# A change to a kernel

A Trainium2 kernel in raw Bass. Each change is traced through the code before it is run; then its result is given, and at the end why.

## The inputs

From the reference program:

~~~python
D_MODEL = 1024
BATCH = 1
SEQ = 512
DEPTH = 1
CTX_LEN = 256
GRID_W = 64
HEAD_DIM = 128
N_Q_HEADS = D_MODEL // HEAD_DIM
N_KV_HEADS = N_Q_HEADS // 4
GQA_GROUP = N_Q_HEADS // N_KV_HEADS
ROPE_AXIS_DIM = HEAD_DIM // 2
ROPE_THETA = 10000.0
Q_BLOCK = 128
CONV_DIM = D_MODEL
CONV_WIDTH = 31
PEER_HEADS = 8
PEER_N_KEYS = 128
PEER_EXPERTS = PEER_N_KEYS * PEER_N_KEYS
PEER_TOPK = 16
PEER_KEY_DIM = 256
PEER_HALF = PEER_KEY_DIM // 2
PEER_CHUNK = 128
N_MOD = 6
EPS = 1e-6
Q_W = N_Q_HEADS * HEAD_DIM
KV_W = N_KV_HEADS * HEAD_DIM
IN_SPLITS = (Q_W, Q_W + KV_W, Q_W + 2 * KV_W, Q_W + 2 * KV_W + 2 * CONV_DIM, Q_W + 2 * KV_W + 2 * CONV_DIM + D_MODEL)
IN_W = IN_SPLITS[-1] + D_MODEL
N_MIXERS = 4
HEAD_DIM_2 = 64
N_Q_HEADS_2 = D_MODEL // HEAD_DIM_2
N_KV_HEADS_2 = 4
GQA_GROUP_2 = N_Q_HEADS_2 // N_KV_HEADS_2
ATTN_Q_DIM = N_Q_HEADS_2 * HEAD_DIM_2
ATTN_KV_DIM = N_KV_HEADS_2 * HEAD_DIM_2
ATTN_IN_DIM = ATTN_Q_DIM + 2 * ATTN_KV_DIM
SWA_WINDOW = 128
def setup_inputs(seed=0):
    out = dict(first_inputs(seed))
    for name, value in second_inputs(seed + 1).items():
        if name != "x":
            out[name + "_2"] = value
    return out
def setup_inputs(seed=0):
    import zlib
    import numpy as np
    out = dict(_drawn_inputs(seed))
    spreads = {}
    factors = {'ctx': 4.949,
     'b_mod': 3.969,
     'norm1_g': 2.966,
     'q_norm_g': 8.0,
     'k_norm_g': 8.0,
     'conv_b': 8.0,
     'conv_ln_g': 3.062,
     'conv_ln_b': 8.0,
     'norm_mix_2': 5.83,
     'norm_ffn_2': 4.054,
     'swa_sinks_2': 30.808}
    for name, (base, spread) in spreads.items():
        noise = np.random.default_rng([zlib.crc32(name.encode()), seed]).standard_normal(out[name].shape)
        drawn = base * np.exp(spread * noise) if base else spread * noise
        out[name] = __import__('jax').numpy.asarray(drawn.astype(out[name].dtype))
    for name, factor in factors.items():
        out[name] = (out[name] * factor).astype(out[name].dtype)
    return out
~~~

## The kernel

This version passes the check below. Parts that the changes do not touch are left out, as marked.

~~~python
from contextlib import ExitStack
import concourse.bass as bass
from concourse import mybir
F32 = mybir.dt.float32
F32R = mybir.dt.float32r
BF16 = mybir.dt.bfloat16
U32 = mybir.dt.uint32
ACT = mybir.ActivationFunctionType
ALU = mybir.AluOpType
AX = mybir.AxisListType
P = 128
D = 1024
KT = D // P
T = 512
# ... lines 15 to 25 left out
NK = 128
NH2, HD2 = 16, 64
FF = 2816
FT = FF // P
EPS = 1e-6
MOD_N = 6 * KT
# ... lines 32 to 35 left out
U = MOD1
# ... lines 37 to 40 left out
CO = GC + KT
WO = CO + KT
WQ = WO + KT
EU = WQ + HP
EV = EU + NK
SW = EV + NK
SO = SW + 12
GU = SO + KT
# ... lines 49 to 51 left out
RAW = RAW_SLOTS
SPLIT = 2
BANKS = 4
SWB = (0, 2, 3, 1, 0, 2, 3, 3, 3, 3, 3, 3)
# ... lines 56 to 60 left out
PICKS = PH * TOPK
VS = 8
AHEAD = 28
# ... lines 64 to 69 stand in the diff
                  ("conv_b", KT), ("ln_g", KT), ("ln_b", KT), ("q_g", 1), ("k_g", 1), ("mix", KT), ("ffn", KT),
                  ("final2", KT), ("c", 2 * KT), ("sinks", NH2), ("slopes", NH2), ("ident", P), ("ones", P),
                  ("perm", P), ("iota", P), ("zero", 1)):
# ... lines 73 to 122 left out
A_BIAS = A_S2 + 6 * 1024
# ... lines 124 to 126 left out
def build(nc, panels, mod2_d, small, xT_d, ctxT_d, rope_d, keys_d, dist_d, w_d, ge_d, out):
    with ExitStack() as ctx:
        def sb(name, shape, dt=F32):
            return ctx.enter_context(nc.sbuf_tensor(name, shape, dt))
        def sem(name):
            return ctx.enter_context(nc.semaphore(name))
        x = sb("x", [P, KT, T])
        raw = sb("raw", [P, RAW, D])
        whi = sb("whi", [P, SPLIT, D], F32R)
        wlo = sb("wlo", [P, SPLIT, D], F32R)
        a_hi = sb("a_hi", [P, KT, T], F32R)
        a_lo = sb("a_lo", [P, KT, T], F32R)
        b_hi = sb("b_hi", [P, KT, T], F32R)
        b_lo = sb("b_lo", [P, KT, T], F32R)
        sm = sb("sm", [P, SMALL_N])
        mod = sb("mod", [P, MOD_N, 2])
        gs1 = sb("gs1", [P, KT])
        gs1c = sb("gs1c", [P, KT])
        gs2 = sb("gs2", [P, KT])
# ... lines 146 to 149 left out
        sq = sb("sq", [P, 2, T])
        rstd = sb("rstd", [P, T])
        nt = sb("nt", [P, 2, T])
        ar = sb("ar", [P, ARENA])
        ps = ctx.enter_context(nc.psum_tensor("ps", [P, 8, T], F32))
# ... lines 155 to 164 left out
        def col(name, i=0, n=1):
            at = SMALL[name][0] + i
            return sm[:, at:at + n]
        ident, ones, perm = col("ident", 0, P), col("ones", 0, P), col("perm", 0, P)
        f32 = lambda ap: ap.bitcast(F32)
        def sems(names):
            return [sem(n) for n in names.split()]
        landed = [sem(f"landed{i}") for i in range(RAW)]
        hi_ready = sem("hi_ready")
        lo_ready = sem("lo_ready")
        used = sem("used")
        bank_done = sem("bank_done")
        bank_free = sem("bank_free")
        small_in, x_in, ctx_in, rope_in, keys_in, dist_in, out_written = sems(
            "small_in x_in ctx_in rope_in keys_in dist_in out_written")
        mod_in = [sem(f"mod_in{i}") for i in range(3)]
        mod2_in = [sem(f"mod2_in{i}") for i in range(4)]
# ... lines 182 to 188 stand in the diff
        ksq, kstat, krt, krstd, kn, krot, kcos, ksin, k_done = sems("ksq kstat krt krstd kn krot kcos ksin k_done")
        qn_ready, qscale = sems("qn_ready qscale")
        v_feat_ready, v_turned, v_done = sems("v_feat_ready v_turned v_done")
        sc_ready, top_ready, mx_ready, p_ready, rs_ready, pn_ready, pt_ready, pt_done, pv_ready, ohi_ready, o_ready = sems(
            "sc_ready top_ready mx_ready p_ready rs_ready pn_ready pt_ready pt_done pv_ready ohi_ready o_ready")
        cv_sum, cv_stat, cv_xc, cv_sq, cv_used, cv_rt, cv_t, cv_act, cv_hi, cv_ready = sems(
            "cv_sum cv_stat cv_xc cv_sq cv_used cv_rt cv_t cv_act cv_hi cv_ready")
        mhi_ready, m_ready = sems("mhi_ready m_ready")
        qk_ready, s_ready, s_done, soft_d, soft_e, picks, pick_ready = sems(
            "qk_ready s_ready s_done soft_d soft_e picks pick_ready")
        zeros_ready, zero_out = sems("zeros_ready zero_out")
# ... lines 200 to 209 left out
        gs_ready, up_ready, act_done, dhi_ready, dlo_ready, y2_done, out_done = sems("gs_ready up_ready act_done dhi_ready dlo_ready y2_done out_done")
# ... lines 211 to 252 left out
        bias = area(A_BIAS, NH2, 256)
        p2T = area(A_PT2, 6, 512)
        hid = area(A_FF, FT, T)
        rstd1 = area(A_R1, T)
        gain3, root3 = gs1, gs1c
        def mod2_bank(n):
# ... lines 259 to 264 stand in the diff
            return g - U if g < EV else g - U - NK
        ROUNDS = 1 + (MOD_RING - MOD1) // RAW
        block = ctx.enter_context(nc.Block())
        @block.sync
        def _(sp):
            sp.dma_start(sm[:, :], small).then_inc(small_in, 16)
            def load(g, u):
                sp.dma_start(raw[:, u, :], panels[g]).then_inc(landed[u], 16)
            def load_dyn(i, g0, u):
                sp.wait_ge(lo_ready, i * 4 + (g0 + u - RAW + 1 - U))
# ... lines 275 to 303 left out
            for n in range(ZEROS):
                rows_ = slice(n * NK // ZEROS, (n + 1) * NK // ZEROS)
                sp.dma_start(w_d[rows_, :, 0:ND].rearrange("i j t -> j i t"),
                             rstd[:, 0:ND].unsqueeze(1).to_broadcast([P, NK // ZEROS, ND])).then_inc(zero_out, 16)
# ... lines 308 to 310 left out
            def load_mod2(n, slot):
                sp.dma_start(mod2_ring[:, slot, :], mod2_d[bass.ds(n, 1)].rearrange("a p n -> (a p) n")).then_inc(mod2_in[slot], 16)
            sp.wait_ge(o_ready, NH + 2)
            for n in range(RAW):
                load_mod2(n, n)
            def next_mod2(pair):
# ... lines 317 to 323 stand in the diff
                    next_mod2(pair_at[n])
            for u in range(4):
                load_dyn(0, WQ, u)
# ... lines 327 to 333 stand in the diff
                    load_dyn(i, WQ, u)
            def load_wg(i, u):
                sp.dma_start(w_ring[:, u, 0:ND], w_d[bass.ds(i * 4 + u, 1), :, 0:ND].rearrange("a p n -> (a p) n")).then_inc(wg_in[u], 16)
                sp.dma_start(ge_ring[:, u, 0:ND], ge_d[bass.ds(i * 4 + u, 1), :, 0:ND].rearrange("a p n -> (a p) n")).then_inc(wg_in[u], 16)
            for done in scattered:
                sp.wait_ge(done, 16 * PH * TOPK)
            for u in range(4):
                sp.wait_ge(ge_out[u], 16)
# ... lines 342 to 366 left out
        def _(pe):
            def panel(g, u, bank, hi, lo, free, ready=None, each=None):
                pe.wait_ge(lo_ready, g + (1 - U))
                pe.wait_ge(bank_free, free)
                for k in range(KT):
                    if ready:
                        pe.wait_ge(ready[0], ready[1] + k + 1)
                    w_h = whi[:, u % SPLIT, k * P:(k + 1) * P]
                    w_l = wlo[:, u % SPLIT, k * P:(k + 1) * P]
                    pe.matmul(bank, w_h, hi[:, k, :], start=(k == 0), stop=False)
                    pe.matmul(bank, w_h, lo[:, k, :], start=False, stop=False)
                    last = pe.matmul(bank, w_l, hi[:, k, :], start=False, stop=(k == KT - 1))
                    if k == KT - 1:
# ... lines 380 to 404 stand in the diff
                        if not (ready and two and u < 2):
                            panel(i * 4 + (first + u), u, ps[:, banks[u], :], hi, lo, i * 4 + (r_of(first) + u + 1), ready if u == 0 else None,
                                  each if u == 0 else None)
                        elif u == 0:
                            two_panels(first, hi, lo, r_of(first) + 1, ready)
                        if after:
                            after(i, u)
                    if after:
                        after(i, 4)
                four(0, ready, each)
                if count > 4:
                    with pe.Fori(1, count // 4) as i:
                        four(i)
            def norm_stat(n, k, src_width=T, bank=4):
                pe.wait_ge(sq_ready, n * KT + k + 1)
                pe.matmul(ps[:, bank, 0:src_width], ones, sq[:, k % 2, 0:src_width], start=(k == 0),
                          stop=(k == KT - 1)).then_inc(sq_used, 1)
            def norm_stats(n, src_width=T, bank=4):
                for k in range(KT):
                    norm_stat(n, k, src_width, bank)
            def norm_total(n, acc, bank=4):
                pe.wait_ge(sq_used, n * KT + KT - 1)
                pe.matmul(ps[:, bank, :], ones, acc, start=True, stop=False)
                pe.wait_ge(sq_ready, n * KT + KT)
                pe.matmul(ps[:, bank, :], ones, sq[:, (KT - 1) % 2, :], start=False, stop=True).then_inc(sq_used, 1)
            def split3(bank, wu, k, hi, lo, first, last):
                w_h = whi[:, wu % SPLIT, k * P:(k + 1) * P]
                w_l = wlo[:, wu % SPLIT, k * P:(k + 1) * P]
                pe.matmul(bank, w_h, hi, start=first, stop=False)
                pe.matmul(bank, w_h, lo, start=False, stop=False)
                return pe.matmul(bank, w_l, hi, start=False, stop=last)
# ... lines 436 to 442 left out
            def turn_rows(g):
                at, bank = 2 * (g % 2), g // 2 * RAW
# ... lines 445 to 590 left out
            with pe.Fori(0, 2 * KT // 4) as i:
                for u in range(4):
                    hi, lo = (a_hi, a_lo) if u % 2 == 0 else (b_hi, b_lo)
# ... lines 594 to 604 left out
            for k in range(KT):
                pe.wait_ge(cv_sq, k + 1)
                pe.matmul(ps[:, 5, :], ones, sq[:, k % 2, :], start=(k == 0), stop=(k == KT - 1)).then_inc(cv_used, 1)
            for k in range(3, KT):
                gate_panel(k)
            def mod2_sums(q):
                pe.wait_ge(folds2, (q + 1) * 2 * KT)
                for n in range(4 * q, 4 * q + 4):
                    pe.matmul(ps[:, mod2_bank(n), n:n + 1], fold2[:, n % 8, :], ones[:, 0:1], start=True, stop=True).then_inc(summed2, 1)
            mod2_sums(0)
            for k in range(KT):
# ... lines 616 to 626 stand in the diff
                if isinstance(i, int) and u == 3:
                    mod2_sums(7)
                for v in ((u - 1,) if 0 < u < 4 else (3,) if u == 4 else ()):
# ... lines 630 to 634 left out
                    elif v == 3:
                        pe.wait_ge(mod_done, 7)
# ... lines 637 to 642 left out
            def rows(g, u, n, split, hi, lo, free=None, last=False, cols=T, rest=None, slot=None):
# ... lines 644 to 647 left out
                for d in (4, 5, 6, 7, 0, 1, 2, 3) if first else range(KT):
                    if first and d < 4:
                        pe.wait_ge(bank_free, free + d + 1)
                    w_h = whi[:, u % SPLIT, d * P:(d + 1) * P]
                    w_l = wlo[:, u % SPLIT, d * P:(d + 1) * P]
# ... lines 653 to 665 left out
            for u in range(4):
                rows(EV + u, u, u, zlo_ready, a_hi, a_lo, None if u else r_of(EU) + NK, cols=ND)
            with pe.Fori(1, NK // 4 - 1) as i:
                for u in range(4):
                    rows(i * 4 + (EV + u), u, i * 4 + u, zlo_ready, a_hi, a_lo, cols=ND)
            for u in range(4):
                n = NK - 4 + u
                last = n == NK - 1
                rows(EV + n, u, n, zlo_ready, a_hi, a_lo, last=last, cols=ND, rest=sparse_rows if last else None, slot=z_slot(n))
# ... lines 675 to 682 stand in the diff
                    last = pe.transpose(ps[:, bank, s * P:(s + 1) * P], v2_feat_sb[:, u, s * P:(s + 1) * P], ident)
                last.then_inc(v2_turned, 1)
            groups = [(b, kt, half) for kt in range(2) for b in reversed(range(TT)) for half in range(2)]
            def swa_scores(m):
                b, kt, half = groups[2 * m]
# ... lines 688 to 696 left out
            def swa_turn(n):
                b, kt, half = groups[n]
# ... lines 699 to 706 left out
            def swa_values(m):
                b, kt, half = groups[2 * m]
# ... lines 709 to 726 left out
            def out_half(u, half):
                if half == 0:
                    pe.wait_ge(lo_ready, SO + u + (1 - U))
                    pe.wait_ge(bank_free, r_of(SO) + u + 1)
# ... lines 731 to 734 left out
                for k in range(4 * half, 4 * half + 4):
                    last = split3(ps[:, 4 + u, :], u, k, b_hi[:, k, :], b_lo[:, k, :], k == 0, k == KT - 1)
                if half:
                    last.then_inc(used, 1)
            swa_panel(0)
# ... lines 740 to 753 stand in the diff
            swa_scores(1)
            swa_panel(8)
            swa_turn(0)
# ... lines 757 to 792 left out
            out_half(0, 1)
            out_half(1, 1)
            for k in range(2, KT):
# ... lines 796 to 803 stand in the diff
                for u in range(4):
                    rows(i * 4 + (DN + u), u, i * 4 + u, dlo_ready, b_hi, b_lo)
            for u in range(FT % 4):
# ... lines 807 to 813 stand in the diff
                act.wait_ge(landed[u % RAW], (g // 4 + ROUNDS) * 16 if i is None else i)
                act.wait_ge(used, g - SPLIT + 1)
                act.activation(whi[:, u % SPLIT, :], raw[:, u % RAW, :], ACT.Copy).then_inc(hi_ready, 1)
            def hi_next(i, first, u):
                hi(i * 4 + (first + u + 1), first + u + 1, (i + ((first + u + 1) // 4 + ROUNDS)) * 16)
            def step(i, first, u):
                hi_next(i, first, u)
                act.wait_ge(used, i * 4 + (first + u + 1))
            def norm_sq_tile(n, k, src, width=T):
                if n or k >= 2:
                    act.wait_ge(sq_used, n * KT + k - 1)
                act.activation(sq[:, k % 2, 0:width], src[:, k, 0:width], ACT.Square).then_inc(sq_ready, 1)
            def sum_sq_tile(n, k, acc):
                if k >= 3:
                    act.wait_ge(sq_used, n * KT + k - 1)
                act.activation(sq[:, k % 2, :] if k else acc, x[:, k, :], ACT.Square).then_inc(sq_ready, 1)
            def norm_root(n, rt, bank=4):
                act.wait_ge(sq_used, (n + 1) * KT)
                act.activation(rt, ps[:, bank, :], ACT.Sqrt, bias=EPS, scale=1.0 / D).then_inc(rt_ready, 1)
            def norm_sq(n, src, width=T, rt=rstd[:, :], tiles=range(KT), made=None):
                for k in tiles:
                    if made:
                        act.wait_ge(made, k + 1)
                    norm_sq_tile(n, k, src, width)
                act.wait_ge(sq_used, (n + 1) * KT)
                act.activation(rt, ps[:, 4, 0:width], ACT.Sqrt, bias=EPS, scale=1.0 / D).then_inc(rt_ready, 1)
# ... lines 840 to 842 left out
            def norm_hi(n, dst, shift):
                for k in range(KT):
                    norm_hi_tile(n, k, dst, shift)
# ... lines 846 to 1013 left out
            def merged_hi(k):
                act.wait_ge(pair_done, KT + k + 1)
                act.activation(a_hi[:, k, :], merged[:, k, :], ACT.Copy).then_inc(mhi_ready, 1)
            for k in range(KT):
                hi_next(k // 4, CO, k % 4)
                if k:
                    merged_hi(k - 1)
            merged_hi(KT - 1)
            def only_panels(first, count):
# ... lines 1023 to 1040 stand in the diff
                    hi_next(n // 4, WQ, u)
                act.wait_ge(used, WQ + n + 1)
                act.activation(q_key[:, u % 2, :], ps[:, u, :], ACT.Copy).then_inc(bank_free, 1)
                act.wait_ge(bank_free, 4 + r_of(WQ) + n + 1)
                act.sem_inc(qk_ready, 1)
            def gelu(i, s, between=None):
                u, later = s % 4, s // 4
                hi(i * 8 + (EU + s + 1), EU + s + 1, (i * 2 + (later + (EU + u + 1) // 4 + ROUNDS)) * 16)
                if between:
                    between()
                act.wait_ge(used, i * 8 + (EU + s + 1))
# ... lines 1052 to 1095 left out
            for u in range(4):
                if u < 3:
                    z_hi(NK // 4 - 1, u + 1)
                hi_next(NK // 4 - 1, EV, u)
            act.wait_ge(fold_s, 1)
            for k in range(KT):
                act.wait_ge(y_done, k + 1)
# ... lines 1103 to 1119 stand in the diff
                    act.activation(bias[:, h, :], dist[:, 0, :], ACT.Copy, scale=col("slopes", h)).then_inc(bias_ready, 1)
            def swa_panel_hi(p):
                hi_next((p - 5) // 4, SW + 4, (p - 5) % 4)
            groups = [(b, kt, half) for kt in range(2) for b in reversed(range(TT)) for half in range(2)]
            def swa_exp(n):
# ... lines 1125 to 1127 left out
                for r in range(4):
                    act.activation(s2[:, n % 6, r * 256 + at:(r + 1) * 256], s2[:, n % 6, r * 256 + at:(r + 1) * 256], ACT.Exp,
                                   bias=tiny[:, o + 4 + r:o + 5 + r], accum_out=tiny[:, o + 8 + r:o + 9 + r]).then_inc(e2, 1)
# ... lines 1131 to 1138 left out
            def swa_hi(m):
                b, kt, half = groups[2 * m]
# ... lines 1141 to 1189 left out
            swa_out(13)
            swa_hi(6)
            swa_out(14)
# ... lines 1193 to 1201 stand in the diff
                    wide_hi(k - 1)
            wide_hi(KT - 1)
            def gate_up(i, first=False):
# ... lines 1205 to 1211 stand in the diff
                            act.wait_ge(act_done, i * 2 + (u // 2 - 1))
                        act.activation(sq[:, u // 2, :], nt[:, u // 2, :], ACT.Silu).then_inc(gate_ready, 1)
            gate_up(0, True)
            with act.Fori(1, 2 * FT // 4 - 1) as i:
                gate_up(i)
            def hid_hi(i, u):
                n = i * 4 + u
                if not isinstance(n, int) or n >= 4:
                    act.wait_ge(used, n + (DN - 4 + 1))
# ... lines 1221 to 1226 left out
            act.wait_ge(act_done, FT)
            for u in range(4):
                if u == 3:
                    hid_hi(0, 4)
                hi_next(0, DN, u)
            with act.Fori(1, FT // 4) as i:
                for u in range(4):
                    hid_hi(i, u + 1)
# ... lines 1235 to 1241 stand in the diff
                dve.wait_ge(hi_ready, g + (1 - U))
                dve.tensor_tensor(wlo[:, u % SPLIT, :], raw[:, u % RAW, :], f32(whi[:, u % SPLIT, :]), ALU.subtract).then_inc(lo_ready, 1)
            def lo_next(i, first, u):
                lo(i * 4 + (first + u + 1), u + 1)
            def done(i, first, u):
                dve.wait_ge(used, i * 4 + (first + u + 1))
            def step(i, first, u):
                lo_next(i, first, u)
                dve.wait_ge(used, i * 4 + (first + u + 1))
            def norm_rstd(n, r=rstd[:, :]):
                dve.wait_ge(rt_ready, n + 1)
                dve.reciprocal(r, r).then_inc(rstd_ready, 1)
                dve.wait_ge(rstd_ready, n + 1)
            def norm_apply(m, src, gain, shift, hi_, lo_, width=T, r=rstd[:, :], middle=None):
                def low(k):
                    dve.wait_ge(nhi_ready, m * KT + k + 1)
                    dve.scalar_tensor_tensor(lo_[:, k, 0:width], nt[:, k % 2, 0:width], shift(k), f32(hi_[:, k, 0:width]),
                                             ALU.add, ALU.subtract).then_inc(h_ready, 1)
                for k in range(KT):
                    if middle and k == KT // 2:
                        middle()
                    if k >= 2:
                        low(k - 2)
                        dve.wait_ge(h_ready, m * KT + k - 1)
                    elif m:
                        dve.wait_ge(h_ready, m * KT)
                    dve.scalar_tensor_tensor(nt[:, k % 2, 0:width], src[:, k, 0:width], gain(k), r,
                                             ALU.mult, ALU.mult).then_inc(nt_ready, 1)
                low(KT - 2)
                low(KT - 1)
            def add_sq(n, k, acc):
                dve.wait_ge(sq_ready, n * KT + k + 1)
                if k >= 2:
                    dve.wait_ge(sq_used, n * KT + k)
                dve.tensor_tensor(acc, acc, sq[:, k % 2, :], ALU.add).then_inc(sq_used, 2 if k == 1 else 1)
# ... lines 1277 to 1501 left out
            def fold_half(q, half):
                pair = 2 * q + half
                if half == 0 and q >= 2:
                    dve.wait_ge(summed2, 4 * (q - 1))
                for n in range(2 * pair, 2 * pair + 2):
                    dve.wait_ge(mod2_in[n % RAW], (q + 1) * 16)
                at, ring = q % 2 * 4 + 2 * half, 2 * half
                fold([(fold2[:, at:at + 2, :], mod2_ring[:, ring:ring + 2, :], 0)], folds2, pair * KT)
# ... lines 1510 to 1540 left out
            dve.wait_ge(bank_free, r_of(CO) + BANKS)
            for k in range(KT):
                if k < KT - 1:
                    lo(CO + k + 2, k + 2)
                dve.wait_ge(used, CO + k + 1)
                dve.tensor_tensor(nt[:, k % 2, :], gate_c[:, k, :], ps[:, k % 4, :], ALU.mult).then_inc(co_mul, 1)
                dve.wait_ge(co_mul, KT + k + 1)
                dve.sem_inc(bank_free, 1)
                dve.tensor_tensor(merged[:, k, :], merged[:, k, :], nt[:, k % 2, :], ALU.add).then_inc(pair_done, 1)
                if k:
# ... lines 1551 to 1556 stand in the diff
                dve.wait_ge(summed2, first + count)
                dve.tensor_tensor(mod[:, MOD1 + first:MOD1 + first + count, 0], ps[:, mod2_bank(first), first:first + count],
                                  col("b_mod", MOD1 + first, count), ALU.add).then_inc(mod_done, 1)
            add_mod2(0, KT)
            dve.wait_ge(mod_done, 4)
            def add_to_x(first, count, gain, ready0, arrived):
                with dve.Fori(0, count // 4) as i:
                    for u in range(4):
# ... lines 1565 to 1567 left out
                        if gain is None:
                            dve.tensor_tensor(xn, ps[:, u, :], xn, ALU.add).then_inc(x_ready, 1)
                        else:
# ... lines 1571 to 1594 stand in the diff
            i1u = i1.bitcast(U32)
            HK = TT * TOPK
            lo_n, pick_n = [2], [0]
            def next_lo():
                m = lo_n[0]
                lo(WQ + m, m % 4)
# ... lines 1601 to 1611 left out
            def top16(src, rep, vals_, idx, before=None):
                made = [pick(dve.max(v[:, 0:8], s)) for v, s in zip(vals_, src)]
# ... lines 1614 to 1789 left out
            def await_bank(k, layer, first_of_next):
                if k < KT - 1:
                    dve.wait_ge(bank_done, layer * (KT - 1) + k + 1)
                else:
                    dve.wait_ge(used, first_of_next)
            def scaled_lo(m, k, gain):
                dve.wait_ge(nhi_ready, m * KT + k + 1)
                dve.scalar_tensor_tensor(a_lo[:, k, :], x[:, k, :], gain, f32(a_hi[:, k, :]), ALU.mult, ALU.subtract).then_inc(h_ready, 1)
            for k in range(KT):
# ... lines 1799 to 1806 stand in the diff
                dve.wait_ge(used, SW + p + 1)
                dve.tensor_tensor(k2[:, kt, :], ps[:, SWB[p], :], rstd[:, :], ALU.mult).then_inc(bank_free, 1)
            def value2(u, p):
                dve.wait_ge(used, SW + p + 1)
                dve.tensor_tensor(v2_feat_sb[:, u, :], ps[:, SWB[p], :], rstd[:, :], ALU.mult).then_inc(v2_feat, 1)
                dve.wait_ge(v2_feat, u + 1)
                dve.sem_inc(bank_free, 1)
            def value2_out(u, bank):
                dve.wait_ge(v2_turned, u + 1)
                dve.tensor_copy(v2[:, :, u * P:(u + 1) * P], ps[:, bank, :].rearrange("p (s n) -> p s n", n=P)).then_inc(v2_done, 1)
            def query2(n, p):
                dve.wait_ge(used, SW + p + 1)
                dve.scalar_tensor_tensor(q2[:, n, :], ps[:, SWB[p], :], HD2 ** -0.5, rstd[:, :], ALU.mult, ALU.mult).then_inc(bank_free, 1)
            def residual(first, count):
# ... lines 1821 to 1834 stand in the diff
            query2(1, 3)
            groups = [(b, kt, half) for kt in range(2) for b in reversed(range(TT)) for half in range(2)]
            def swa_bias(n):
                b, kt, half = groups[n]
# ... lines 1839 to 1863 left out
            def swa_lo(m):
                b, kt, half = groups[2 * m]
# ... lines 1866 to 1878 left out
            def pair_norm(m):
                swa_norm(2 * m)
                swa_norm(2 * m + 1)
# ... lines 1882 to 1888 stand in the diff
            key2(1, 6)
            swa_panel_lo(8)
            dve.wait_ge(fold_g, 3)
# ... lines 1892 to 1931 left out
            dve.wait_ge(y1_ready, KT)
            for k in range(KT):
                if k:
# ... lines 1935 to 1953 stand in the diff
                            dve.wait_ge(gate_ready, p + (2 * KT - 1))
                        dve.tensor_tensor(nt[:, u // 2, :], ps[:, u, :], rstd[:, :], ALU.mult).then_inc(gs_ready, 1)
                        dve.wait_ge(gs_ready, p + 1)
                        dve.sem_inc(bank_free, 1)
                    else:
                        at = slice(p, p + 1) if isinstance(p, int) else bass.ds(p, 1)
                        dve.tensor_tensor(hid[:, at, :], ps[:, u, :], rstd[:, :], ALU.mult).then_inc(up_ready, 1)
                        dve.wait_ge(up_ready, p + 1)
                        dve.sem_inc(bank_free, 1)
# ... lines 1963 to 1979 left out
            with dve.Fori(1, FT // 4) as i:
                for u in range(4):
                    hid_lo(i, u + 1)
                    lo_next(i, DN, u)
            hid_lo(FT // 4, 1)
            lo_next(FT // 4, DN, 0)
# ... lines 1986 to 1992 stand in the diff
        @block.gpsimd
        def _(pool):
            nc.gpsimd.memset(g_pad[:, :, 0:PAD], 0.0)
# ... lines 1996 to 2042 left out
def kernel(**inputs):
# ... lines 2044 to 2074 left out
    half, quarter = P // 2, P // 4
# ... lines 2076 to 2081 left out
        first = d % half < quarter
# ... lines 2083 to 2093 left out
        "ffn": tiles(a["norm_ffn_2"][0]), "final2": tiles(a["final_norm_2"]),
# ... lines 2095 to 2112 left out
~~~

## The check

Each version is built for the chip and then run in the instruction-level simulator with its race detector on. The run must end, and the outputs must be finite and agree with the reference within bounds. A version can fail by a data race, a semaphore race, a deadlock, NaN or inf, wrong values, a read of memory that it has not written, or a refusal by the build. The simulator fills memory that was never written with NaN and refuses most reads of bytes that still belong to an earlier tile.

## Change 1, to the kernel above

~~~diff
--- before.py
+++ after.py
@@ -64,6 +64,7 @@
 GE_SLOTS = 8
 PACE_AT = 22
 LAG = 3
+HT = T // 2
 SMALL = {}
 _at = 0
 for _name, _n in (("b_mod", MOD_N), ("norm1", KT), ("norm2", KT), ("final1", KT), ("conv_w", KT * TAPS),
@@ -182,7 +183,7 @@
         c_ready, folds2, summed2, mod_done, half_done, row_ready, cols_done = sems("c_ready folds2 summed2 mod_done half_done row_ready cols_done")
         sq_ready, sq_used, rt_ready, rstd_ready, nt_ready, nhi_ready, h_ready = sems(
             "sq_ready sq_used rt_ready rstd_ready nt_ready nhi_ready h_ready")
-        x_ready = sem("x_ready")
+        x_ready, wo_half_done = sems("x_ready wo_half_done")
         gate_ready, pair_done, co_mul = sems("gate_ready pair_done co_mul")
         pad_ready = sem("pad_ready")
         tap_done = [sem(f"tap{t}_done") for t in range(KT)]
@@ -259,6 +260,8 @@
             return 7 if n < KT or n >= MOD2A else 6
         def values_bank(m):
             return 2 if m < 3 else 2 + m % 2
+        def wo_bank(k, half):
+            return k - 1 if half else k % 4
         def z_slot(n):
             return KT - 1 if n == NK - 1 else n % 4
         def r_of(g):
@@ -317,7 +320,7 @@
                 sp.wait_ge(folds2, (pair - 1) * KT)
                 for n in range(2 * pair, 2 * pair + 2):
                     load_mod2(n, n % RAW)
-            pair_at = {3: 2, 4: 3, 8: 4, 9: 5, 11: 6, 12: 7, 13: 8, 14: 9, 19: 10, 20: 11, 21: 12, 22: 13, 23: 14, 24: 15}
+            pair_at = {3: 2, 4: 3, 8: 4, 9: 5, 11: 6, 12: 7, 13: 8, 14: 9, 17: 10, 18: 11, 20: 12, 21: 13, 22: 14, 24: 15}
             for n in range(2 * KT + 4):
                 load_dyn(0, GC + RAW + n, 0)
                 if n in pair_at:
@@ -327,7 +330,7 @@
                 if 2 * KT + 4 + u in pair_at:
                     next_mod2(pair_at[2 * KT + 4 + u])
             next_mod2(pair_at[2 * KT + 8])
-            sp.wait_ge(h_ready, 3 * KT)
+            sp.wait_ge(h_ready, 4 * KT)
             sp.dma_start(keys, keys_d).then_inc(keys_in, 16)
             with sp.Fori(1, (EV - WQ) // 4) as i:
                 for u in range(4):
@@ -380,25 +383,32 @@
                         last.then_inc(used, 1)
                     if each:
                         each(k)
+            def half_total(half):
+                cols = slice(half * HT, (half + 1) * HT)
+                pe.wait_ge(sq_used, 2 * KT + 6)
+                pe.matmul(ps[:, 4, cols], ones, rstd[:, cols], start=True, stop=False)
+                pe.wait_ge(sq_ready, (3 + half) * KT)
+                pe.matmul(ps[:, 4, cols], ones, sq[:, 0, cols], start=False, stop=False)
+                pe.matmul(ps[:, 4, cols], ones, sq[:, 1, cols], start=False, stop=True).then_inc(sq_used, 8 if half else 2)
             def two_panels(g, hi, lo, free, ready):
-                def tile(u, k):
-                    if k == 0:
+                def tile(u, k, half):
+                    cols = slice(half * HT, (half + 1) * HT)
+                    if k == 0 and half == 0:
                         pe.wait_ge(lo_ready, g + u + (1 - U))
                         pe.wait_ge(bank_free, free + u)
                     if u == 0:
-                        pe.wait_ge(ready[0], ready[1] + k + 1)
-                    w_h = whi[:, u, k * P:(k + 1) * P]
-                    w_l = wlo[:, u, k * P:(k + 1) * P]
-                    pe.matmul(ps[:, u, :], w_h, hi[:, k, :], start=(k == 0), stop=False)
-                    pe.matmul(ps[:, u, :], w_h, lo[:, k, :], start=False, stop=False)
-                    last = pe.matmul(ps[:, u, :], w_l, hi[:, k, :], start=False, stop=(k == KT - 1))
-                    if k == KT - 1:
+                        pe.wait_ge(ready[0], ready[1] + half * KT + k + 1)
+                    last = split3(ps[:, u, cols], u, k, hi[:, k, cols], lo[:, k, cols], k == 0, k == KT - 1)
+                    if k == KT - 1 and half:
                         last.then_inc(used, 1)
-                for s in range(KT + LAG):
-                    if s < KT:
-                        tile(0, s)
-                    if s >= LAG:
-                        tile(1, s - LAG)
+                for half in range(2):
+                    for s in range(KT + LAG):
+                        if s < KT:
+                            tile(0, s, half)
+                        if s >= LAG:
+                            tile(1, s - LAG, half)
+                        if half == 0 and s == 4:
+                            half_total(1)
             def strips(first, count, hi, lo, after=None, ready=None, banks=(0, 1, 2, 3), two=False, each=None):
                 def four(i, ready=None, each=None):
                     for u in range(4):
@@ -616,11 +626,25 @@
                 panel(CO + k, k % 4, ps[:, k % 4, :], b_hi, b_lo, r_of(CO) + k + 1, (cv_ready, 0) if k == 0 else None)
                 if k in (1, 3, 5):
                     mod2_sums((k + 1) // 2)
-            for k in range(KT):
+            def wo_half(k, half):
+                cols = slice(half * HT, (half + 1) * HT)
+                if half == 0:
+                    pe.wait_ge(lo_ready, WO + k + (1 - U))
+                    pe.wait_ge(bank_free, r_of(WO) + k + 1)
+                elif k == KT - 1:
+                    pe.wait_ge(mod_done, 5)
+                for d in range(KT):
+                    last = split3(ps[:, wo_bank(k, half), cols], k, d, a_hi[:, d, cols], a_lo[:, d, cols], d == 0, d == KT - 1)
+                    if d == 3 and k == KT - 2 and half:
+                        half_total(0)
+                last.then_inc(used if half else wo_half_done, 1)
+            for k in range(KT - 2):
                 panel(WO + k, k, ps[:, k % 4, :], a_hi, a_lo, r_of(WO) + k + 1, (m_ready, 0) if k == 0 else None)
                 if k in (3, 5):
                     mod2_sums((k + 5) // 2)
-            norm_total(2, rstd[:, :])
+            for half in range(2):
+                for k in (KT - 2, KT - 1):
+                    wo_half(k, half)
             pe.wait_ge(mod_done, 4)
             mod2_sums(6)
             def key_scores(i, u):
@@ -675,8 +699,8 @@
             pe.wait_ge(y_done, 2)
             def swa_panel(p):
                 first = p == 0
-                panel(SW + p, p % 4, ps[:, SWB[p], :], a_hi, a_lo, r_of(SW) + (p + 1 if p < 7 else p + 4), (h_ready, 3 * KT) if first else None,
-                      (lambda k: norm_stat(3, k, bank=1)) if first else None)
+                panel(SW + p, p % 4, ps[:, SWB[p], :], a_hi, a_lo, r_of(SW) + (p + 1 if p < 7 else p + 4), (h_ready, 4 * KT) if first else None,
+                      (lambda k: norm_stat(4, k, bank=1)) if first else None)
             def turn_v(u, bank):
                 pe.wait_ge(v2_feat, u + 1)
                 for s in range(TT):
@@ -740,14 +764,14 @@
             swa_panel(1)
             swa_panel(2)
             turn_v(0, 4)
-            pe.wait_ge(rt_ready, 4)
+            pe.wait_ge(rt_ready, 5)
             swa_panel(3)
             swa_panel(4)
-            norm_total(4, rstd1, bank=6)
+            norm_total(5, rstd1, bank=6)
             swa_panel(5)
             swa_panel(6)
             pe.wait_ge(v2_done, 1)
-            pe.wait_ge(rt_ready, 5)
+            pe.wait_ge(rt_ready, 6)
             pe.wait_ge(bank_free, r_of(SW) + 10)
             swa_scores(0)
             swa_panel(7)
@@ -796,8 +820,8 @@
                 panel(SO + k, k % 4, ps[:, 4 + k % 4, :], b_hi, b_lo, r_of(SO) + k + 1)
             def last_stat(i, u):
                 if isinstance(i, int) and u == 0:
-                    norm_total(5, rstd[:, :])
-            strips(GU, 2 * FT, a_hi, a_lo, last_stat, (h_ready, 4 * KT))
+                    norm_total(6, rstd[:, :])
+            strips(GU, 2 * FT, a_hi, a_lo, last_stat, (h_ready, 5 * KT))
             for u in range(4):
                 rows(DN + u, u, u, dlo_ready, b_hi, b_lo, None if u else r_of(DN))
             with pe.Fori(1, FT // 4) as i:
@@ -807,7 +831,7 @@
                 n = FT - FT % 4 + u
                 rows(DN + n, u, n, dlo_ready, b_hi, b_lo, last=n == FT - 1)
             pe.wait_ge(y2_done, 5)
-            norm_stats(6)
+            norm_stats(7)
         @block.scalar
         def _(act):
             def hi(g, u, i=None):
@@ -1023,18 +1047,44 @@
                 with act.Fori(0, count // 4) as i:
                     for u in range(4):
                         hi_next(i, first, u)
-            for k in range(KT):
+            for k in range(KT - 1):
                 hi_next(k // 4, WO, k % 4)
                 if k:
                     act.wait_ge(x_ready, k)
                     sum_sq_tile(2, k - 1, rstd[:, :])
                 if k == 5:
                     act.activation(tiny[:, 50:51], col("zero"), ACT.Sqrt)
-            act.wait_ge(x_ready, KT)
-            sum_sq_tile(2, KT - 1, rstd[:, :])
-            norm_root(2, rstd[:, :])
+            def half_sq(k, half):
+                cols = slice(half * HT, (half + 1) * HT)
+                act.wait_ge(x_ready, (KT if half else KT - 2) + k - (KT - 2) + 1)
+                act.wait_ge(sq_used, 2 * KT + k - 1)
+                act.activation(sq[:, k % 2, cols], x[:, k, cols], ACT.Square).then_inc(sq_ready, (6 if k == KT - 2 else 2) if half else 1)
+            def half_root(half):
+                cols = slice(half * HT, (half + 1) * HT)
+                act.wait_ge(sq_used, (3 + half) * KT)
+                act.activation(rstd[:, cols], ps[:, 4, cols], ACT.Sqrt, bias=EPS, scale=1.0 / D).then_inc(rt_ready, 1)
+            def half_hi(k, half):
+                cols = slice(half * HT, (half + 1) * HT)
+                act.wait_ge(nt_ready, (2 + half) * KT + k + 1)
+                act.activation(b_hi[:, k, cols], nt[:, k % 2, cols], ACT.Identity, bias=mod[:, 3 * KT + k, 0:1]).then_inc(nhi_ready, 1)
+            half_sq(KT - 2, 0)
+            half_sq(KT - 1, 0)
+            half_root(0)
+            hi_next(1, WO, 3)
+            half_hi(0, 0)
+            half_hi(1, 0)
+            half_sq(KT - 2, 1)
+            half_hi(2, 0)
+            half_hi(3, 0)
+            half_hi(4, 0)
+            half_sq(KT - 1, 1)
             hi(WQ + 1, 1, ((WQ + 1) // 4 + ROUNDS) * 16)
-            norm_hi(2, b_hi, lambda k: mod[:, 3 * KT + k, 0:1])
+            half_hi(5, 0)
+            half_hi(6, 0)
+            half_root(1)
+            half_hi(7, 0)
+            for k in range(KT):
+                half_hi(k, 1)
             def key_queries(n):
                 u = n % 4
                 if n:
@@ -1103,17 +1153,17 @@
                 act.wait_ge(used, SW if k == KT - 1 else SW - 1)
                 act.activation(a_hi[:, k, :], x[:, k, :], ACT.Copy, scale=gain3[:, k:k + 1]).then_inc(nhi_ready, 1)
                 if k >= 2:
-                    act.wait_ge(sq_used, 3 * KT + k - 1)
+                    act.wait_ge(sq_used, 4 * KT + k - 1)
                 act.activation(sq[:, k % 2, :], x[:, k, :], ACT.Square, scale=root3[:, k:k + 1]).then_inc(sq_ready, 1)
             hi_next(0, SW, 0)
-            act.wait_ge(sq_used, 4 * KT)
+            act.wait_ge(sq_used, 5 * KT)
             act.activation(rstd[:, :], ps[:, 1, :], ACT.Sqrt, bias=EPS * EPS, scale=1.0 / D).then_inc(rt_ready, 1)
             for u in range(1, 4):
                 hi_next(0, SW, u)
             for k in range(KT):
-                sum_sq_tile(4, k, rstd1)
+                sum_sq_tile(5, k, rstd1)
             hi_next(0, SW + 4, 0)
-            norm_root(4, rstd1, 6)
+            norm_root(5, rstd1, 6)
             act.wait_ge(dist_in, 16)
             def bias_tiles(n):
                 for h in range(2 * n, 2 * n + 2):
@@ -1193,9 +1243,9 @@
             swa_out(15)
             swa_hi(7)
             def wide_hi(k):
-                act.wait_ge(x_ready, KT + k + 1)
+                act.wait_ge(x_ready, KT + 2 + k + 1)
                 act.activation(a_hi[:, k, :], x[:, k, :], ACT.Copy, scale=col("ffn", k)).then_inc(nhi_ready, 1)
-                sum_sq_tile(5, k, rstd[:, :])
+                sum_sq_tile(6, k, rstd[:, :])
             for k in range(KT):
                 if k:
                     hi_next(k // 4, SO, k % 4)
@@ -1205,7 +1255,7 @@
                 for u in range(4):
                     hi_next(i, GU, u)
                     if first and u == 0:
-                        norm_root(5, rstd[:, :])
+                        norm_root(6, rstd[:, :])
                     if u % 2 == 0:
                         act.wait_ge(gs_ready, i * 2 + (u // 2 + 1))
                         if not first:
@@ -1235,7 +1285,7 @@
                     hi_next(i, DN, u)
             hid_hi(FT // 4, 1)
             hi_next(FT // 4, DN, 0)
-            norm_sq(6, x, made=y2_done)
+            norm_sq(7, x, made=y2_done)
         @block.vector
         def _(dve):
             def lo(g, u):
@@ -1551,6 +1601,8 @@
                     merged_lo(k - 1)
                 if k < 4:
                     fold_half(2 + k // 2, k % 2)
+                if k == 6:
+                    fold_half(4, 0)
             merged_lo(KT - 1)
             lo(WO + 1, 1)
             def add_mod2(first, count):
@@ -1571,24 +1623,74 @@
                             dve.scalar_tensor_tensor(xn, ps[:, u, :], mod[:, bass.ds(n + gain, 1), 0], xn, ALU.mult, ALU.add).then_inc(x_ready, 1)
                         dve.wait_ge(x_ready, n + (ready0 + 1))
                         dve.sem_inc(bank_free, 1)
-            for k in range(KT):
-                if k < KT - 1:
-                    lo(WO + k + 2, k + 2)
+            for k in range(KT - 2):
+                lo(WO + k + 2, k + 2)
                 if k > 1:
                     add_sq(2, k - 1, rstd[:, :])
                 done(0, WO, k)
                 dve.scalar_tensor_tensor(x[:, k, :], ps[:, k % 4, :], mod[:, 2 * KT + k, 0:1], x[:, k, :], ALU.mult, ALU.add).then_inc(x_ready, 1)
                 dve.wait_ge(x_ready, k + 1)
                 dve.sem_inc(bank_free, 1)
-                if k < 6:
-                    fold_half(4 + k // 2, k % 2)
-                if k == 6:
-                    add_mod2(KT, 2 * KT)
-                    dve.wait_ge(mod_done, 5)
-                    dve.scalar_tensor_tensor(gs2[:, :], mod[:, 4 * KT:5 * KT, 0], 1.0, col("norm2", 0, KT), ALU.add, ALU.mult).then_inc(mod_done, 1)
-                    dve.wait_ge(mod_done, 6)
-            norm_rstd(2)
-            norm_apply(2, x, lambda k: gs2[:, k:k + 1], lambda k: mod[:, 3 * KT + k, 0:1], b_hi, b_lo, middle=lambda: lo(WQ + 1, 1))
+                if k < 5:
+                    fold_half((9 + k) // 2, (9 + k) % 2)
+            add_mod2(KT, 2 * KT)
+            dve.wait_ge(mod_done, 5)
+            dve.scalar_tensor_tensor(gs2[:, :], mod[:, 4 * KT:5 * KT, 0], 1.0, col("norm2", 0, KT), ALU.add, ALU.mult).then_inc(mod_done, 1)
+            dve.wait_ge(mod_done, 6)
+            add_sq(2, 5, rstd[:, :])
+            def half_add(k, half):
+                cols = slice(half * HT, (half + 1) * HT)
+                if half:
+                    dve.wait_ge(used, WO + k + 1)
+                else:
+                    dve.wait_ge(wo_half_done, k - (KT - 2) + 1)
+                dve.scalar_tensor_tensor(x[:, k, cols], ps[:, wo_bank(k, half), cols], mod[:, 2 * KT + k, 0:1], x[:, k, cols], ALU.mult, ALU.add).then_inc(x_ready, 1)
+                if half:
+                    dve.wait_ge(x_ready, KT + k - (KT - 2) + 1)
+                    dve.sem_inc(bank_free, 1)
+            def half_norm(k, half):
+                cols = slice(half * HT, (half + 1) * HT)
+                if k >= 2:
+                    dve.wait_ge(h_ready, (2 + half) * KT + k - 1)
+                else:
+                    dve.wait_ge(h_ready, (2 + half) * KT)
+                dve.scalar_tensor_tensor(nt[:, k % 2, cols], x[:, k, cols], gs2[:, k:k + 1], rstd[:, cols], ALU.mult, ALU.mult).then_inc(nt_ready, 1)
+            def half_low(k, half):
+                cols = slice(half * HT, (half + 1) * HT)
+                dve.wait_ge(nhi_ready, (2 + half) * KT + k + 1)
+                dve.scalar_tensor_tensor(b_lo[:, k, cols], nt[:, k % 2, cols], mod[:, 3 * KT + k, 0:1], f32(b_hi[:, k, cols]),
+                                         ALU.add, ALU.subtract).then_inc(h_ready, 1)
+            half_add(KT - 2, 0)
+            half_add(KT - 1, 0)
+            norm_rstd(2, rstd[:, 0:HT])
+            half_norm(0, 0)
+            half_norm(1, 0)
+            lo(WQ, 0)
+            half_low(0, 0)
+            half_norm(2, 0)
+            half_add(KT - 2, 1)
+            half_low(1, 0)
+            half_norm(3, 0)
+            half_low(2, 0)
+            half_norm(4, 0)
+            half_add(KT - 1, 1)
+            half_low(3, 0)
+            half_norm(5, 0)
+            half_low(4, 0)
+            lo(WQ + 1, 1)
+            half_norm(6, 0)
+            half_low(5, 0)
+            half_norm(7, 0)
+            half_low(6, 0)
+            half_low(7, 0)
+            norm_rstd(3, rstd[:, HT:T])
+            half_norm(0, 1)
+            half_norm(1, 1)
+            for k in range(2, KT):
+                half_low(k - 2, 1)
+                half_norm(k, 1)
+            half_low(KT - 2, 1)
+            half_low(KT - 1, 1)
             held = tiny[:, 56:64]
             iota16 = col("iota", 0, TOPK)
             flat = lambda ap: ap.rearrange("p a b -> p (a b)")
@@ -1799,8 +1901,8 @@
                 await_bank(k, 0, SW)
                 dve.scalar_tensor_tensor(x[:, k, :], ps[:, k, :], mod[:, 5 * KT + k, 0:1], x[:, k, :], ALU.mult, ALU.add).then_inc(y_done, 1)
                 if k:
-                    scaled_lo(3, k - 1, gain3[:, k - 1:k])
-            scaled_lo(3, KT - 1, gain3[:, KT - 1:KT])
+                    scaled_lo(4, k - 1, gain3[:, k - 1:k])
+            scaled_lo(4, KT - 1, gain3[:, KT - 1:KT])
             def swa_panel_lo(p):
                 lo(SW + p, p % 4)
             def key2(kt, p):
@@ -1821,14 +1923,14 @@
                 for n in range(first, first + count):
                     dve.scalar_tensor_tensor(x[:, n, :], x[:, n, :], col("final1", n), rstd1, ALU.mult, ALU.mult).then_inc(y1_ready, 1)
             swa_panel_lo(1)
-            norm_rstd(3)
+            norm_rstd(4)
             swa_panel_lo(2)
             key2(0, 0)
             swa_panel_lo(3)
             value2(0, 1)
             swa_panel_lo(4)
             for k in range(1, KT - 1):
-                add_sq(4, k, rstd1)
+                add_sq(5, k, rstd1)
             query2(0, 2)
             value2_out(0, 4)
             swa_panel_lo(5)
@@ -1882,7 +1984,7 @@
             query2(2, 4)
             dve.tensor_scalar(less_sinks[:, :], col("sinks", 0, NH2), -1.0, None, ALU.mult).then_inc(fold_g, 1)
             swa_panel_lo(6)
-            norm_rstd(4, rstd1)
+            norm_rstd(5, rstd1)
             query2(3, 5)
             swa_panel_lo(7)
             residual(0, 4)
@@ -1935,19 +2037,19 @@
                     lo_next(k // 4, SO, k % 4)
                 dve.wait_ge(used, SO + k + 1)
                 dve.tensor_tensor(x[:, k, :], ps[:, 4 + k % 4, :], x[:, k, :], ALU.add).then_inc(x_ready, 1)
-                dve.wait_ge(x_ready, KT + k + 1)
+                dve.wait_ge(x_ready, KT + 2 + k + 1)
                 dve.sem_inc(bank_free, 1)
                 if k:
-                    scaled_lo(4, k - 1, col("ffn", k - 1))
+                    scaled_lo(5, k - 1, col("ffn", k - 1))
                 if k > 1:
-                    add_sq(5, k - 1, rstd[:, :])
-            scaled_lo(4, KT - 1, col("ffn", KT - 1))
+                    add_sq(6, k - 1, rstd[:, :])
+            scaled_lo(5, KT - 1, col("ffn", KT - 1))
             def gate_up(i, first=False):
                 for u in range(4):
                     p = i * 2 + u // 2
                     lo_next(i, GU, u)
                     if first and u == 0:
-                        norm_rstd(5)
+                        norm_rstd(6)
                     dve.wait_ge(used, i * 4 + (GU + u + 1))
                     if u % 2 == 0:
                         if not first:
@@ -1986,7 +2088,7 @@
             for k in range(KT):
                 await_bank(k, 1, PANELS)
                 dve.tensor_tensor(x[:, k, :], ps[:, k, :], x[:, k, :], ALU.add).then_inc(y2_done, 1)
-            norm_rstd(6)
+            norm_rstd(7)
             dve.wait_ge(y2_done, KT)
             for k in range(KT):
                 dve.scalar_tensor_tensor(x[:, k, :], x[:, k, :], col("final2", k), rstd[:, :], ALU.mult, ALU.mult).then_inc(out_done, 1)
~~~

### Trace

1. The diff in order:
   - HT=256, and a new semaphore `wo_half_done`.
   - `wo_bank`: k=6 uses banks 2/5, k=7 uses banks 3/6.
   - SP: `pair_at` moves pairs 10-14; the keys wait becomes h_ready 32.
   - PE: `half_total` on bank 4. `two_panels` goes by column halves in banks 0/1. WO panels 6 and 7 go by halves. Norm numbers 3-6 become 4-7.
   - ACT: `half_sq`, `half_root`, `half_hi` on sq, rstd, b_hi.
   - DVE: one fold moved into CO k=6, the gs2 work moved after WO k=5, and `half_add`, `half_norm`, `half_low`.
   - Later waits shift: sq_ready, sq_used, nhi_ready and h_ready by 8, rt_ready and rstd_ready by 1, x_ready by 2.

2. Do the moved mod2 loads and folds form a cycle? With four slots, SP trip n follows the lo of panel GC+n.
   - `fold_half(4, 0)` (pair 8) runs in CO k=6. Its load is at n=13, behind lo index 13 (CO k=3) and fold 6 (CO k=2). It needs summed2 ≥ 12, given by `mod2_sums(2)` after CO panel 3.
   - WO k=0..4 folds pairs 9..13. Pair 9 is loaded at n=14. Pair 10 is loaded at n=17, after lo(WO+1) and fold 8; pair 11 at n=18, after lo(WO+2) and fold 9 (k=0), and it is needed at k=2.
   - Pair 12 is loaded at n=20, after lo(WO+4), made at k=2, and needed at k=3. Its fold needs summed2 ≥ 20, from `mod2_sums(4)` after WO panel 3, which needs folds through pair 9.
   - Pair 13 is loaded at n=21, after lo(WO+5) at the top of k=3 and fold 11. Pair 14 needs fold 12 and pair 15 needs fold 13, both done by k=4.
   Every wait points backwards.

3. `add_mod2(KT, 2 * KT)` waits summed2 24, given by `mod2_sums(5)` after WO panel 5, before any half panel. It reads bank 6 and takes mod_done to 5. PE writes bank 6 in `wo_half(7, 1)` only after `pe.wait_ge(mod_done, 5)`. Bank 6 is thus protected from both collision and overwrite.

4. WO halves. Half 0 of k=6 waits bank_free r_of(WO)+7, meaning WO+2 released bank 2; k=7 likewise bank 3. DVE reads bank 2 while PE is in 3, 5 or, in `half_total(0)`, 4; it reads bank 3 while PE is in 5 or 4. Half 1 of k=6 takes bank 5, last shown with the conv statistics, which cv_ready has passed. Each group has its own start at d=0. Weight slots 0 and 1 stay until `used` WO+7 and WO+8, which only half 1 raises; hi(WQ) waits WO+7 and hi(WQ+1) waits WO+8.

5. sq counts. The base is 16. ACT tiles 0..5 give sq_ready 22. DVE add_sq k=1 gives +2, then k=2..5 give +1 each: sq_used 22. half_sq(6,0) and (7,0) make sq_ready 24; (6,1) adds 6 to reach 30; (7,1) adds 2 to reach 32. `half_total(0)` waits 22 and 24, then raises sq_used to 24; `half_total(1)` waits 32 and raises to 32. Roots wait 24 and 32. The next norm, number 4, starts at 32. Slot reuse: half_sq(6) waits 21, so add 4 has read sq[0]; half_sq(7) waits 22, so add 5 has read sq[1].

6. Could ACT read bank 4 in `half_root(0)` while PE writes the other half of that bank? `half_total(1)` sits after tile(0,4,0), which waited h_ready 21. That needs norms using rstd, which waited rt_ready 3, the completion of `half_root(0)`. Ordered by an explicit chain. The second start clears bits, not data, as the Trainium skill's PSUM page says, and the first group is already closed.

7. The same question for `two_panels`: bank 0 half 0 closes at s=7, and half 1 starts in the next outer trip; bank 1 closes at s=10, and its half 1 starts later still. No group is open when its bank gets a new start. The first halves stay as data. mod2_sums uses the same form of separate starts in one bank, so reading several finished groups is arithmetically sound. Readers wait `used`, raised only in half 1.

8. x_ready: 6 after the loop, then 7, 8 (half 0), 9, 10 (half 1). half_sq waits 7, 8, 9, 10. half_add half 1 waits 9 and 10 before releasing. Norms of tiles 6 and 7 on DVE come after those waits. Later waits use KT+2+k+1, that is, 11 onward. Matches.

9. Cross-engine order, by hand.
   - ACT: sq6, sq7, root0, hi(WQ), h0, h1, sq6', h2, h3, h4, sq7', hi(WQ+1), h5, h6, root1, h7.
   - DVE: add6, add7, rstd, n0, n1, lo(WQ), l0, n2, add6', l1, n3, l2, n4, add7', l3, n5, l4, lo(WQ+1), n6, l5, n7, l6, l7.
   - PE stops at d=3 of `wo_half(6, 1)` for sq_ready 24, which needs only wo_half_done 2, already raised.
   - l0 needs h0, before sq6'. sq6' needs add6', which needs `used` WO+7, from PE alone. h4 needs n4, which precedes add7'. l4 needs h4, before sq7'. lo(WQ+1) needs hi(WQ+1), after sq7', fed by add7'.
   - h7 waits behind root1, which needs PE s=4: l4 and lo(WQ+1), both before l7. bank_free needs only WO+5 free.
   No cycle.

10. nt reuse: n(k) waits h_ready 16+8·half+k-1, so low(k-2) is complete, and low followed the matching hi. For half 1, n0 and n1 wait 24. At last k=7, half 1 waits 30 and ends at h_ready 32. PE half 1 waits 25..32. b_hi writes touch columns PE is not reading. rstd columns 256-511 hold the sum until sq_used 32, then root1 writes them.

11. Rest of the renumbering: h_ready and nhi_ready are 32 at norm 4 and 40 at the wide norm; rt_ready waits are 5, 6, 7, 8. PE's `rt_ready` waits 5 and 6 match. SP's keys wait of 32 comes after WQ..WQ+3 are queued, so both split panels have weights. ACT's key query 0 needs bank_free 4+r_of(WQ)+1 before qk_ready, so all WO reads of banks 5 and 6 precede key scores. Operands are slices of the same buffers in legal memories. Left-out waits on these semaphores, in gpsimd for instance, cannot be checked.

12. Weighing: no printed line fails. The riskiest new access is the bank 6 write in `wo_half(7, 1)`, closed by `pe.wait_ge(mod_done, 5)`; next is the bank 4 write, closed by the h_ready chain. The forecast is that the version passes, with residual doubt only about left-out waits.

Verdict before the run: it passes the check (chance of passing: 85 in 100).

### Result

The version passed the check. It also gave the right result on a Trainium2 chip.

## Why change 1 passed

A near version failed with a data race:

~~~text
PsumBankConflict: PSUM bank conflict (core 0): DVE READ(ps) and the earlier PE WRITE(ps) both use PSUM bank 2, partitions 0-31, and nothing orders them: the earlier instruction is PE instruction #2437 and engine DVE is only synchronized with PE instructions through #2404.
Prior Instruction I-3153 :  PE Matmult out=[dt.float32@ps_set+1280:[[4096, 128], [1, 256]]] in=[dt.float32r@a_hi_set+1280:[[4096, 128], [1, 256]], dt.float32r@wlo_set+256:[[2048, 128], [1, 128]]] start_tensor_calc=False stop_tensor_calc=False tile_size=(128, 128) tile_position=(0, 0) 
[cut]
~~~

From that version to this one:

~~~diff
--- before.py
+++ after.py
@@ -261,4 +261,6 @@
         def values_bank(m):
             return 2 if m < 3 else 2 + m % 2
+        def wo_bank(k, half):
+            return k - 1 if half else k % 4
         def z_slot(n):
             return KT - 1 if n == NK - 1 else n % 4
@@ -630,6 +632,8 @@
                     pe.wait_ge(lo_ready, WO + k + (1 - U))
                     pe.wait_ge(bank_free, r_of(WO) + k + 1)
+                elif k == KT - 1:
+                    pe.wait_ge(mod_done, 5)
                 for d in range(KT):
-                    last = split3(ps[:, k % 4, cols], k, d, a_hi[:, d, cols], a_lo[:, d, cols], d == 0, d == KT - 1)
+                    last = split3(ps[:, wo_bank(k, half), cols], k, d, a_hi[:, d, cols], a_lo[:, d, cols], d == 0, d == KT - 1)
                     if d == 3 and k == KT - 2 and half:
                         half_total(0)
@@ -1641,5 +1645,5 @@
                 else:
                     dve.wait_ge(wo_half_done, k - (KT - 2) + 1)
-                dve.scalar_tensor_tensor(x[:, k, cols], ps[:, k % 4, cols], mod[:, 2 * KT + k, 0:1], x[:, k, cols], ALU.mult, ALU.add).then_inc(x_ready, 1)
+                dve.scalar_tensor_tensor(x[:, k, cols], ps[:, wo_bank(k, half), cols], mod[:, 2 * KT + k, 0:1], x[:, k, cols], ALU.mult, ALU.add).then_inc(x_ready, 1)
                 if half:
                     dve.wait_ge(x_ready, KT + k - (KT - 2) + 1)
~~~

In the near version both halves of panel KT-2 went to `ps[:, k % 4, cols]`, bank 2. `half_add(KT - 2, 0)` reads that bank after only `dve.wait_ge(wo_half_done, k - (KT - 2) + 1)`, while PE goes on to the second half. The message's write at `ps_set+1280` is 2·512+256: bank 2, second half. With `a_hi_set+1280` and `wlo_set+256` it is the third matmul of d=2, the ninth of that half. #2404 plus 24 matmuls of `wo_half(KT - 1, 0)` plus 9 is #2437, so the read is very likely `half_add(KT - 2, 0)`. Disjoint columns do not help. The message and the Trainium skill's PSUM page give the same rule: two engines must be ordered per bank and 32-partition quadrant, whatever the columns.

`return k - 1 if half else k % 4` sends the second halves to banks 5 and 6, so neither DVE read shares a bank with the half PE then writes. Bank 6 still holds mod2 sums that DVE reads in `add_mod2(KT, 2 * KT)`; `pe.wait_ge(mod_done, 5)` puts PE's write after that read. Bank 4 is also split by columns, but `half_total(1)` follows h_ready 21, which depends on `half_root(0)`.

The trace in hindsight. The forecast was right. Step 4 decided it: first halves in banks 2 and 3, second halves in 5 and 6, so the early reads and later writes do not meet. Step 3 closed bank 6 with mod_done 5, and step 6 closed bank 4. Step 4's remark on the last use of bank 5 rested partly on left-out lines, and step 11 named left-out waits as unchecked. The pass settles that doubt for the simulator's check; the separate chip run gave the right result.

To carry over. When a PSUM panel is split by columns so another engine can read the first half early, check that the second half's matmuls use another bank or wait for that read. Then check who last read the bank newly chosen.
